# Transformer block: RMS norms, causal attention with distance bias, squared-ReLU MLP

A Trainium2 kernel in raw Bass, and a series of changes to it. Each change is traced through the code, then its result is given.

The kernel runs one transformer block over 256 tokens as two 128-row blocks, then a last RMS norm, with one instruction stream per engine and semaphores as the only order between engines. Weights stream through the four `raw` slots; ScalarE rounds each half slot into `w_hi` and VectorE puts the remainder into `w_lo`, counted by `hi_done` and `lo_done`, and TensorE multiplies high and low parts in separate passes. Attention is pipelined over four chunks of four heads: while chunk `c` is projected, chunk `c - 1` passes through scores, softmax, values and the transposed output `oT`. `mix` and `mix_last` accumulate the output projection over k = 0 to 7 in the `ACC` banks, `residual` adds it to `h_sb`, and the MLP repeats the scheme over 16 chunks with `up`, a squared ReLU and `down`. Each norm sums squares into `stat`, takes a root on ScalarE and a reciprocal on VectorE, and leaves scaled rows in `y_sb` for transposition or for the final store.

## The inputs

The reference program's inputs, by name, type and shape:

~~~text
x: float32 [1, 256, 1024]
rel_bias: float32 [32, 16]
norm_mix: float32 [1, 1024]
norm_mlp: float32 [1, 1024]
mlp_up: float32 [1, 1024, 4096]
mlp_down: float32 [1, 4096, 1024]
a_w_in: float32 [1, 1024, 3072]
a_w_out: float32 [1, 1024, 1024]
b_w_in: float32 [0, 1024, 1280]
b_sinks: float32 [0, 16]
b_w_out: float32 [0, 1024, 1024]
c_w_in: float32 [0, 1024, 1864]
c_kv_norm: float32 [0, 256]
c_w_uk: float32 [0, 256, 16, 64]
c_w_uv: float32 [0, 256, 16, 64]
c_w_out: float32 [0, 1024, 1024]
final_norm: float32 [1024]
~~~

## The kernel

This version passes the check below.

~~~python
from contextlib import ExitStack
import numpy as np
import concourse.bass as bass
from concourse import mybir
F32 = mybir.dt.float32
F32R = mybir.dt.float32r
ALU = mybir.AluOpType
ACT = mybir.ActivationFunctionType
P = 128
D = 1024
T = 256
TB = T // P
KB = D // P
HEADS = 16
DH = D // HEADS
PAIRS = HEADS // 2
F = 4 * D
CW = 256
CHUNKS_IN = D // CW
CHUNKS_OUT = D // CW
CHUNKS_UP = F // CW
CE = D * CW // P
HALF = CE // 2
SLOTS = 4
OUT0 = 3 * CHUNKS_IN
MLP0 = OUT0 + CHUNKS_OUT
UNITS = 6
BUCKETS = 32
MAX_DIST = 128
BV = P + T
EPS = 1e-6
MASKED = 3.0e38
SCALE = DH ** -0.5
HI, LO = 0, 1
def shape_constants():
    dist = T - 1 - np.arange(BV)
    n = np.maximum(dist, 0)
    exact = BUCKETS // 2
    large = exact + (np.log(np.maximum(n, 1) / exact) / np.log(MAX_DIST / exact) * (BUCKETS - exact)).astype(np.int64)
    bucket = np.where(n < exact, n, np.minimum(large, BUCKETS - 1))
    onehot = (np.arange(BUCKETS)[:, None] == bucket[None, :]) & (dist >= 0)[None, :]
    fill = np.broadcast_to(np.where(dist < 0, MASKED, 0.0), (HEADS, BV))
    return {
        "identity": np.eye(P, dtype=np.float32),
        "bucket_onehot": onehot.astype(np.float32),
        "causal_fill": np.ascontiguousarray(fill, dtype=np.float32),
    }
def build(nc, x, rel_bias, norm_mix, norm_mlp, mlp_up, mlp_down, w_in, w_out, final_norm,
          identity, bucket_onehot, causal_fill, out):
    x_rows = x[0].rearrange("(b p) d -> b p d", p=P)
    out_rows = out[0].rearrange("(b p) d -> b p d", p=P)
    w_in_v = w_in[0].rearrange("(k p) n -> p k n", p=P)
    w_out_v = w_out[0].rearrange("(k p) n -> p k n", p=P)
    up_v = mlp_up[0].rearrange("(k p) n -> p k n", p=P)
    down_v = mlp_down[0].rearrange("(k p) n -> p k n", p=P)
    bias_dram = nc.dram_tensor("bias_by_distance", [HEADS, BV], F32, kind="Internal").ap()
    with ExitStack() as ctx:
        def sb(name, shape, dt=F32):
            return ctx.enter_context(nc.sbuf_tensor(name, shape, dt))
        def sem(name):
            return ctx.enter_context(nc.semaphore(name))
        h_sb = sb("h_sb", [P, TB, D])
        y_sb = sb("y_sb", [P, TB, D])
        yT = sb("yT", [P, KB, 2, T], F32R)
        raw = sb("raw", [P, SLOTS, CE])
        w_hi = sb("w_hi", [P, SLOTS, CE], F32R)
        w_lo = sb("w_lo", [P, SLOTS, CE], F32R)
        qT = sb("qT", [P, 2, T])
        kT = sb("kT", [P, 2, T])
        v_sb = sb("v_sb", [P, TB, D])
        bias_sb = sb("bias_sb", [P, 4, T])
        probs = sb("probs", [P, 4, 3 * P])
        pT = sb("pT", [P, 4, 3 * P])
        o_sb = sb("o_sb", [P, 2, TB, P])
        oT = sb("oT", [P, PAIRS, 2, T], F32R)
        negmax = sb("negmax", [P, 2, 4])
        rowsum = sb("rowsum", [P, 2, 4])
        rinv = sb("rinv", [P, 2, 4])
        part = sb("part", [P, 2, T])
        z_sb = sb("z_sb", [P, 2, T])
        s_sb = sb("s_sb", [P, 2, T])
        hT = sb("hT", [P, 2, 2, 2, T], F32R)
        gain = sb("gain", [P, D])
        ones = sb("ones", [1, P])
        ident = sb("ident", [P, P])
        rel_sb = sb("rel_sb", [BUCKETS, HEADS])
        onehot_sb = sb("onehot_sb", [BUCKETS, BV])
        fill_sb = sb("fill_sb", [HEADS, BV])
        bv_sb = sb("bv_sb", [HEADS, BV])
        stat = sb("stat", [P, 6, 5])
        SS0, SS1, PART_VAR, SD, RSTD = range(5)
        bank = [ctx.enter_context(nc.psum_tensor(f"bank{i}", [P, 512], F32)) for i in range(8)]
        UNIT = [0, 1]
        SCORE = [2, 3, 4, 5]
        PV, OTB = 6, 7
        GAIN = [2, 3]
        BIAS = 2
        ACC = [[0, 1], [2, 3]]
        UP = [4, 5]
        NORM = [[4, 5], [6, 7]]
        raw_full = [sem(f"raw_full{i}") for i in range(SLOTS)]
        x_loaded = [sem(f"x_loaded{i}") for i in range(TB)]
        ident_loaded, tables_loaded = sem("ident_loaded"), sem("tables_loaded")
        gain_first, gain_next, bias_loaded = sem("gain_first"), sem("gain_next"), sem("bias_loaded")
        bias_summed, bias_vec, bias_stored = sem("bias_summed"), sem("bias_vec"), sem("bias_stored")
        raw_first, gain_spread, ones_made = sem("raw_first"), sem("gain_spread"), sem("ones_made")
        raw_free, scores_seen = sem("raw_free"), sem("scores_seen")
        hi_done, lo_done = sem("hi_done"), sem("lo_done")
        ss_early, ss_late, var_done, sd_done = sem("ss_early"), sem("ss_late"), sem("var_done"), sem("sd_done")
        rstd_done, y_done = sem("rstd_done"), sem("y_done")
        yt_done, yhi_done, ylo_done = sem("yt_done"), sem("yhi_done"), sem("ylo_done")
        unit_done, v_ready, part_done, qk_ready = sem("unit_done"), sem("v_ready"), sem("part_done"), sem("qk_ready")
        scores_done, biased, exp_done = sem("scores_done"), sem("biased"), sem("exp_done")
        pt_done, pt_ready = sem("pt_done"), sem("pt_ready")
        rinv_done, pv_done, o_ready = sem("rinv_done"), sem("pv_done"), sem("o_ready")
        ot_done, othi_done, ot_ready = sem("ot_done"), sem("othi_done"), sem("ot_ready")
        mix_done, wout_used, h_done = sem("mix_done"), sem("wout_used"), sem("h_done")
        up_done, upart_done, z_done = sem("up_done"), sem("upart_done"), sem("z_done")
        s_done, hhi_done, hT_ready = sem("s_done"), sem("hhi_done"), sem("hT_ready")
        down_done, mlp_done, h2_done = sem("down_done"), sem("mlp_done"), sem("h2_done")
        out_ready, stored = sem("out_ready"), sem("stored")
        block = ctx.enter_context(nc.Block())
        def cols(slot_tensor, slot):
            return slot_tensor[:, slot, :].rearrange("p (k n) -> p k n", k=KB)
        def rows(slot_tensor, slot):
            return slot_tensor[:, slot, :].rearrange("p (k n) -> p k n", k=2)
        @block.sync
        def _(sp):
            def load(slot, src, split):
                if split is not None:
                    sp.wait_ge(lo_done, split)
                    sp.sem_inc(raw_free, 1)
                n = CE // src.shape[1]
                nc.sync.dma_start(raw[:, slot, :].rearrange("p (k n) -> p k n", n=n), src
                                  ).then_inc(raw_full[slot], 16)
            nc.sync.dma_start(h_sb[:, 0, :], x_rows[0]).then_inc(x_loaded[0], 16)
            nc.sync.dma_start(gain[0:1, :], norm_mix).then_inc(gain_first, 16)
            nc.sync.dma_start(ident[:], identity).then_inc(ident_loaded, 16)
            nc.sync.dma_start(cols(raw, 0)[:, 0:4, :], w_in_v[:, 0:4, 2 * D:2 * D + CW]).then_inc(raw_first, 16)
            nc.sync.dma_start(h_sb[:, 1, :], x_rows[1]).then_inc(x_loaded[1], 16)
            nc.sync.dma_start(cols(raw, 0)[:, 4:8, :], w_in_v[:, 4:8, 2 * D:2 * D + CW]).then_inc(raw_full[0], 16)
            load(1, w_in_v[:, :, 0:CW], None)
            load(2, w_in_v[:, :, D:D + CW], None)
            load(3, w_out_v[:, 6:8, :], None)
            with sp.Fori(1, CHUNKS_IN) as c:
                for slot, base in enumerate((2 * D, 0, D)):
                    load(slot, w_in_v[:, :, bass.ds(c * CW + base, CW)], 6 * c - 4 + 2 * slot)
            for q in range(3):
                load(q, w_out_v[:, 2 * q:2 * q + 2, :], 2 * (OUT0 + q - 3 + 1))
            with sp.Fori(0, CHUNKS_UP // 2) as i:
                for r in range(2):
                    load(2 * r, up_v[:, :, bass.ds(i * 2 * CW + r * CW, CW)], 8 * i + 26 + 4 * r)
                    load(2 * r + 1, down_v[:, bass.ds(i * 4 + 2 * r, 2), :], 8 * i + 28 + 4 * r)
            for tb in range(TB):
                for b in range(2):
                    own = slice(b * 512, (b + 1) * 512)
                    sp.wait_ge(out_ready, 2 * tb + b + 1)
                    nc.sync.dma_start(out_rows[tb][:, own], y_sb[:, tb, own]).then_inc(stored, 16)
            sp.wait_ge(stored, 16 * 2 * TB)
            sp.wait_ge(bias_stored, 16)
        @block.gpsimd
        def _(pool):
            nc.gpsimd.dma_start(rel_sb[:], rel_bias).then_inc(tables_loaded, 16)
            nc.gpsimd.dma_start(onehot_sb[:], bucket_onehot).then_inc(tables_loaded, 16)
            nc.gpsimd.dma_start(fill_sb[:], causal_fill).then_inc(tables_loaded, 16)
            pool.wait_ge(bias_vec, 1)
            nc.gpsimd.dma_start(bias_dram, bv_sb[:]).then_inc(bias_stored, 16)
            pool.wait_ge(bias_stored, 16)
            def tiles(a):
                src = bass.AP(tensor=bias_dram.tensor, offset=bias_dram.offset + a * (4 * BV),
                              ap=[[1, P], [BV, 4], [1, T]])
                nc.gpsimd.dma_start(bias_sb[:], src).then_inc(bias_loaded, 16)
            tiles(0)
            pool.wait_ge(y_done, 2 * TB)
            nc.gpsimd.dma_start(gain[:], norm_mlp.partition_broadcast(P).rearrange("p a d -> p (a d)")
                                ).then_inc(gain_next, 16)
            with pool.Fori(1, CHUNKS_IN) as a:
                pool.wait_ge(biased, 4 * a)
                tiles(a)
            pool.wait_ge(y_done, 4 * TB)
            nc.gpsimd.dma_start(gain[:], final_norm.partition_broadcast(P)).then_inc(gain_next, 16)
        @block.tensor
        def _(pe):
            mm = nc.tensor.matmul
            def transposes(norm, tb):
                if norm == 0 and tb == 0:
                    pe.wait_ge(ident_loaded, 16)
                for b in range(2):
                    pe.wait_ge(y_done, 2 * (norm * TB + tb) + b + 1)
                    for k in range(4):
                        last = nc.tensor.transpose(bank[NORM[tb][b]][:, k * P:(k + 1) * P],
                                                   y_sb[:, tb, (4 * b + k) * P:(4 * b + k + 1) * P], ident[:])
                    last.then_inc(yt_done, 1)
            def v_unit(c, tb, first):
                if not first:
                    pe.wait_ge(lo_done, 6 * c + 2)
                    pe.wait_ge(qk_ready, 4 * c - 1 + tb)
                wh, wl = cols(w_hi, 0), cols(w_lo, 0)
                acc = bank[UNIT[tb]][:, 0:CW]
                tok = slice(tb * P, (tb + 1) * P)
                for k in range(KB):
                    if first and k % 4 == 0:
                        pe.wait_ge(ylo_done, 2 * tb + k // 4 + 1)
                        if k and tb == 0:
                            transposes(0, 1)
                        pe.wait_ge(lo_done, k // 4 + 1)
                    mm(acc, yT[:, k, HI, tok], wh[:, k, :], start=(k == 0), stop=False)
                    mm(acc, yT[:, k, HI, tok], wl[:, k, :], start=False, stop=False)
                    last = mm(acc, yT[:, k, LO, tok], wh[:, k, :], start=False, stop=(k == KB - 1))
                last.then_inc(unit_done, 1)
            def qk_unit(c, u):
                slot = u // 2
                pe.wait_ge(lo_done, 6 * c + 2 * slot + 2)
                if u < 4:
                    pe.wait_ge(v_ready, 2 * c + u - 1)
                else:
                    pe.wait_ge(qk_ready, 4 * c + u - 3)
                feature_unit(bank[UNIT[u % 2]], slot, u % 2).then_inc(unit_done, 1)
            def feature_unit(dst, slot, i):
                wh, wl = cols(w_hi, slot), cols(w_lo, slot)
                own = slice(i * P, (i + 1) * P)
                for k in range(KB):
                    mm(dst[:], wh[:, k, own], yT[:, k, :, :], start=(k == 0), stop=False, skip_group_check=True)
                    last = mm(dst[:, 0:T], wl[:, k, own], yT[:, k, HI, :], start=False, stop=(k == KB - 1),
                              skip_group_check=True)
                return last
            def scores(a, p):
                pe.wait_ge(qk_ready, 4 * a + 3 + p)
                heads = [(bank[SCORE[2 * p + h]], slice(h * DH, (h + 1) * DH)) for h in range(2)]
                for dst, dims in heads:
                    mm(dst[:, 0:P], qT[dims, p, P:T], kT[dims, p, 0:P], start=True, stop=True)
                for dst, dims in heads:
                    mm(dst[:, P:3 * P], qT[dims, p, 0:P], kT[dims, p, :], start=True, stop=True
                       ).then_inc(scores_done, 1)
            def probs_T(a, p):
                for h in range(2):
                    pe.wait_ge(exp_done, 4 * a + 2 * p + h + 1)
                    for b in range(3):
                        last = nc.tensor.transpose(bank[SCORE[2 * p + h]][:, b * P:(b + 1) * P],
                                                   probs[:, 2 * p + h, b * P:(b + 1) * P], ident[:])
                    last.then_inc(pt_done, 1)
            def values(a, p, first):
                if p == 1:
                    pe.wait_ge(o_ready, 2 * a + 1)
                for h in range(2):
                    s = 2 * p + h
                    pe.wait_ge(pt_ready, 4 * a + s + 1)
                    vcol = bass.ds(a * (4 * DH) + s * DH, DH)
                    o0 = bank[PV][:, h * DH:(h + 1) * DH]
                    o1 = bank[PV][:, P + h * DH:P + (h + 1) * DH]
                    mm(o0, pT[:, s, 0:P], v_sb[:, 0, vcol], start=True, stop=True)
                    mm(o1, pT[:, s, P:2 * P], v_sb[:, 0, vcol], start=True, stop=False)
                    last = mm(o1, pT[:, s, 2 * P:3 * P], v_sb[:, 1, vcol], start=False, stop=True)
                last.then_inc(pv_done, 1)
            def out_T(a, p):
                pe.wait_ge(o_ready, 2 * a + p + 1)
                if p == 1:
                    pe.wait_ge(ot_ready, 2 * a + 1)
                for tb in range(TB):
                    last = nc.tensor.transpose(bank[OTB][:, (1 - tb) * P:(2 - tb) * P], o_sb[:, p, tb, :], ident[:])
                last.then_inc(ot_done, 1)
            def accumulate(lhs, slot, r, tb, start, stop, halves=(0, 1)):
                wh, wl = rows(w_hi, slot), rows(w_lo, slot)
                for l, w, first in ((HI, wh, start), (HI, wl, False), (LO, wh, False)):
                    for c in halves:
                        last = mm(bank[ACC[tb][c]][:], lhs(l), w[:, r, c * 512:(c + 1) * 512],
                                  start=first, stop=(stop and l == LO))
                return last
            def mix(tb, k):
                q = k // 2
                pe.wait_ge(lo_done, 2 * (OUT0 + q) + 2)
                pe.wait_ge(ot_ready, k + 1)
                last = accumulate(lambda l: oT[:, k, l, tb * P:(tb + 1) * P], q, k % 2, tb, k == 0, False)
                if tb == 1 and k % 2:
                    last.then_inc(wout_used, 1)
            def mix_last(tb):
                pe.wait_ge(lo_done, 2 * MLP0)
                pe.wait_ge(ot_ready, PAIRS)
                for c in range(2):
                    for k in (PAIRS - 2, PAIRS - 1):
                        last = accumulate(lambda l: oT[:, k, l, tb * P:(tb + 1) * P], 3, k % 2, tb, False,
                                          k == PAIRS - 1, (c,))
                    last.then_inc(mix_done, 1)
            def up(f, par, i):
                pe.wait_ge(lo_done, 4 * f + 2 * MLP0 + 2)
                feature_unit(bank[UP[i]], 2 * par, i).then_inc(up_done, 1)
            def up_first(i, tb):
                pe.wait_ge(lo_done, 2 * MLP0 + 2)
                wh, wl = cols(w_hi, 0), cols(w_lo, 0)
                own = slice(i * P, (i + 1) * P)
                dst = bank[UP[i]][:, tb * T:(tb + 1) * T].rearrange("p (l n) -> p l n", l=2)
                for k in range(KB):
                    if k % 4 == 0:
                        pe.wait_ge(ylo_done, 2 * (TB + tb) + k // 4 + 1)
                    y = yT[:, k, :, tb * P:(tb + 1) * P]
                    mm(dst, wh[:, k, own], y, start=(k == 0), stop=False)
                    last = mm(dst, wl[:, k, own], y, start=False, stop=(k == KB - 1))
                if tb == TB - 1:
                    last.then_inc(up_done, 1)
            def down(f, par, tb, start=False):
                if tb == 0:
                    pe.wait_ge(lo_done, 4 * f + 2 * MLP0 + 4)
                    pe.wait_ge(hT_ready, 2 * f + 2)
                for i in range(2):
                    last = accumulate(lambda l: hT[:, par, i, l, tb * P:(tb + 1) * P], 2 * par + 1, i, tb,
                                      start and i == 0, False)
                return last
            def down_last(tb):
                pe.wait_ge(lo_done, 4 * CHUNKS_UP + 2 * MLP0)
                pe.wait_ge(hT_ready, 2 * CHUNKS_UP)
                for c in range(2):
                    for i in range(2):
                        last = accumulate(lambda l: hT[:, 1, i, l, tb * P:(tb + 1) * P], 3, i, tb, False,
                                          i == 1, (c,))
                    last.then_inc(mlp_done, 1)
            def step(f, par, start=False):
                for i in range(2):
                    pe.wait_ge(z_done, 2 * f + i + 1)
                    up(f + 1, 1 - par, i)
                down(f, par, 0, start)
                down(f, par, 1, start).then_inc(down_done, 1)
            pe.wait_ge(ones_made, 1)
            pe.wait_ge(gain_first, 16)
            for b in range(2):
                last = mm(bank[GAIN[b]][:], ones[:], gain[0:1, b * 512:(b + 1) * 512], start=True, stop=True)
            last.then_inc(gain_spread, 1)
            transposes(0, 0)
            v_unit(0, 0, True)
            v_unit(0, 1, True)
            pe.wait_ge(tables_loaded, 48)
            mm(bank[BIAS][0:HEADS, 0:BV], rel_sb[:], onehot_sb[:], start=True, stop=True).then_inc(bias_summed, 1)
            for u in range(2, UNITS):
                qk_unit(0, u)
            with pe.Fori(1, CHUNKS_IN) as c:
                scores(c - 1, 0)
                v_unit(c, 0, False)
                scores(c - 1, 1)
                v_unit(c, 1, False)
                probs_T(c - 1, 0)
                qk_unit(c, 2)
                values(c - 1, 0, False)
                probs_T(c - 1, 1)
                qk_unit(c, 3)
                values(c - 1, 1, False)
                out_T(c - 1, 0)
                qk_unit(c, 4)
                out_T(c - 1, 1)
                qk_unit(c, 5)
            a = CHUNKS_IN - 1
            scores(a, 0)
            scores(a, 1)
            for k in range(3):
                mix(0, k)
            probs_T(a, 0)
            probs_T(a, 1)
            for k in range(3, 5):
                mix(0, k)
            values(a, 0, False)
            mix(0, 5)
            values(a, 1, False)
            out_T(a, 0)
            mix(1, 0)
            out_T(a, 1)
            mix(1, 1)
            mix_last(0)
            for k in range(2, PAIRS - 2):
                mix(1, k)
            transposes(1, 0)
            mix_last(1)
            for i in range(2):
                up_first(i, 0)
            transposes(1, 1)
            for i in range(2):
                up_first(i, 1)
            step(0, 0, True)
            step(1, 1)
            with pe.Fori(2, CHUNKS_UP - 2, 2) as f:
                step(f, 0)
                step(f + 1, 1)
            f = CHUNKS_UP - 2
            for i in range(2):
                pe.wait_ge(z_done, 2 * f + i + 1)
                up(f + 1, 1, i)
            down(f, 0, 0)
            down_last(0)
            down(f, 0, 1)
            down_last(1)
        @block.scalar
        def _(act):
            def hi(slot, half, count, full, used=None):
                act.wait_ge(raw_full[slot], full)
                if used is not None:
                    act.wait_ge(used[0], used[1])
                part_of = slice(half * HALF, (half + 1) * HALF)
                nc.scalar.copy(w_hi[:, slot, part_of], raw[:, slot, part_of]).then_inc(hi_done, 1)
            def hi_in(c, slot, half):
                hi(slot, half, None, 16 * c + 16, (unit_done, 6 * c - 4 + 2 * slot))
            def hi_mlp(f, par, down, half, used):
                hi(2 * par + down, half, None,
                   (8 * f + 16 * (6 if not (par and down) else 2) - 8 * par), used)
            def norm_square(n, tb, b, ready, signal):
                act.wait_ge(*ready)
                own = slice(b * 512, (b + 1) * 512)
                nc.scalar.activation(y_sb[:, tb, own], h_sb[:, tb, own], ACT.Square,
                                     accum_out=stat[:, TB * n + tb, SS0 + b:SS0 + b + 1]).then_inc(signal, 1)
            def norm_root(n, tb, late):
                i = TB * n + tb
                act.wait_ge(ss_late, i + 1)
                act.wait_ge(var_done, i + 1)
                nc.scalar.activation(stat[:, i, SD:SD + 1], stat[:, i, SS0 + late:SS0 + late + 1], ACT.Sqrt,
                                     scale=1.0 / D, bias=stat[:, i, PART_VAR:PART_VAR + 1]).then_inc(sd_done, 1)
            def yT_hi(n, tb):
                for b in range(2):
                    act.wait_ge(yt_done, 2 * (TB * n + tb) + b + 1)
                    nc.scalar.copy(yT[:, 4 * b:4 * b + 4, HI, tb * P:(tb + 1) * P],
                                   bank[NORM[tb][b]][:].rearrange("p (k n) -> p k n", k=4)).then_inc(yhi_done, 1)
            def v_copy(c, tb):
                act.wait_ge(unit_done, 6 * c + tb + 1)
                nc.scalar.copy(v_sb[:, tb, bass.ds(c * CW, CW)], bank[UNIT[tb]][:, 0:CW]).then_inc(v_ready, 1)
            def qk_part(c, u):
                act.wait_ge(unit_done, 6 * c + u + 1)
                nc.scalar.activation(part[:, u % 2, :], bank[UNIT[u % 2]][:, T:2 * T], ACT.Copy,
                                     scale=-SCALE if u < 4 else 1.0).then_inc(part_done, 1)
            def softmax_exp(a, s):
                act.wait_ge(biased, 4 * a + s + 1)
                p, h = s // 2, s % 2
                for tb, own in ((0, slice(0, P)), (1, slice(P, 3 * P))):
                    last = nc.scalar.activation(probs[:, s, own], probs[:, s, own], ACT.Exp,
                                                bias=negmax[:, p, 2 * tb + h:2 * tb + h + 1], scale=-1.0,
                                                accum_out=rowsum[:, p, 2 * tb + h:2 * tb + h + 1])
                last.then_inc(exp_done, 1)
            def out_hi(a, p):
                act.wait_ge(ot_done, 2 * a + p + 1)
                nc.scalar.copy(oT[:, bass.ds(a * 2 + p, 1), HI, :].rearrange("p a n -> p (a n)"),
                               bank[OTB][:, T - 1::-1]).then_inc(othi_done, 1)
            def up_part(f, i, lo_half=None):
                act.wait_ge(up_done, 2 * f + i + 1)
                if lo_half is None:
                    nc.scalar.copy(part[:, i, :], bank[UP[i]][:, T:2 * T]).then_inc(upart_done, 1)
                else:
                    nc.scalar.copy(part[:, i, :].rearrange("p (b n) -> p b n", b=TB), lo_half).then_inc(upart_done, 1)
            def h_hi(f, par, i):
                act.wait_ge(s_done, 2 * f + i + 1)
                nc.scalar.copy(hT[:, par, i, HI, :], s_sb[:, i, :]).then_inc(hhi_done, 1)
            def step(f, par, last=False):
                for half in range(2):
                    hi_mlp(f + 1, 1 - par, 1, half, (down_done, f) if not isinstance(f, int) or f else (mix_done, 4))
                for i in range(2):
                    up_part(f + 1, i)
                    if not last:
                        hi_mlp(f + 2, par, 0, i, (up_done, 2 * f + 2))
                    h_hi(f + 1, 1 - par, i)
            nc.scalar.preload_act_table(ACT.Sqrt)
            for tb in range(TB):
                norm_square(0, tb, 0, (x_loaded[tb], 16), ss_late)
                norm_root(0, tb, 0)
                if tb == 0:
                    act.wait_ge(raw_first, 16)
                    nc.scalar.copy(w_hi[:, 0, 0:HALF], raw[:, 0, 0:HALF]).then_inc(hi_done, 1)
                else:
                    hi(0, 1, None, 16)
                yT_hi(0, tb)
            nc.scalar.preload_act_table(ACT.Exp)
            for half in range(2):
                hi(1, half, 2 + half, 16)
            hi(2, 0, None, 16)
            v_copy(0, 0)
            hi(2, 1, None, 16)
            v_copy(0, 1)
            hi_in(1, 0, 0)
            qk_part(0, 2)
            hi_in(1, 0, 1)
            qk_part(0, 3)
            hi_in(1, 1, 0)
            qk_part(0, 4)
            hi_in(1, 1, 1)
            qk_part(0, 5)
            with act.Fori(1, CHUNKS_IN) as c:
                a = c - 1
                hi_in(c, 2, 0)
                softmax_exp(a, 0)
                softmax_exp(a, 1)
                hi_in(c, 2, 1)
                v_copy(c, 0)
                softmax_exp(a, 2)
                softmax_exp(a, 3)
                v_copy(c, 1)
                hi_in(c + 1, 0, 0)
                qk_part(c, 2)
                hi_in(c + 1, 0, 1)
                qk_part(c, 3)
                hi_in(c + 1, 1, 0)
                out_hi(a, 0)
                qk_part(c, 4)
                out_hi(a, 1)
                hi_in(c + 1, 1, 1)
                qk_part(c, 5)
            a = CHUNKS_IN - 1
            softmax_exp(a, 0)
            hi(2, 0, None, 16 * 5, (unit_done, 24))
            softmax_exp(a, 1)
            softmax_exp(a, 2)
            hi(2, 1, None, 16 * 5, (unit_done, 24))
            softmax_exp(a, 3)
            nc.scalar.preload_act_table(ACT.Sqrt)
            for half in range(2):
                hi(3, half, None, 16)
            out_hi(a, 0)
            out_hi(a, 1)
            for half in range(2):
                hi_mlp(0, 0, 0, half, (wout_used, 1))
            norm_square(1, 0, 0, (h_done, 1), ss_early)
            norm_square(1, 0, 1, (h_done, 2), ss_late)
            norm_root(1, 0, 1)
            for half in range(2):
                hi_mlp(0, 0, 1, half, (wout_used, 2))
            yT_hi(1, 0)
            hi_mlp(1, 1, 0, 0, (wout_used, 3))
            norm_square(1, 1, 0, (h_done, 3), ss_early)
            norm_square(1, 1, 1, (h_done, 4), ss_late)
            norm_root(1, 1, 1)
            hi_mlp(1, 1, 0, 1, (wout_used, 3))
            yT_hi(1, 1)
            for i in range(2):
                up_part(0, i, bank[UP[i]][:].rearrange("p (b l n) -> p b l n", b=TB, l=2)[:, :, LO, :])
                h_hi(0, 0, i)
            step(0, 0)
            step(1, 1)
            with act.Fori(2, CHUNKS_UP - 2, 2) as f:
                step(f, 0)
                step(f + 1, 1)
            step(CHUNKS_UP - 2, 0, last=True)
            for tb in range(TB):
                norm_square(2, tb, 0, (h2_done, 2 * tb + 1), ss_early)
                norm_square(2, tb, 1, (h2_done, 2 * tb + 2), ss_late)
                norm_root(2, tb, 1)
        @block.vector
        def _(dve):
            v = nc.vector
            def f32(ap):
                return ap.bitcast(F32)
            def lo(slot, half, count):
                dve.wait_ge(hi_done, count + 1)
                own = slice(half * HALF, (half + 1) * HALF)
                v.tensor_tensor(w_lo[:, slot, own], raw[:, slot, own], f32(w_hi[:, slot, own]), ALU.subtract
                                ).then_inc(lo_done, 1)
            def lo_in(c, slot, half):
                lo(slot, half, 6 * c + 2 * slot + half)
            def lo_mlp(f, par, down, half):
                lo(2 * par + down, half, 4 * f + 2 * MLP0 + 2 * down + half)
            def norm_var(n, tb, early, ready):
                i = TB * n + tb
                dve.wait_ge(*ready)
                v.tensor_scalar(stat[:, i, PART_VAR:PART_VAR + 1], stat[:, i, SS0 + early:SS0 + early + 1],
                                1.0 / D, EPS, ALU.mult, ALU.add).then_inc(var_done, 1)
            def norm_rows(n, tb):
                i = TB * n + tb
                dve.wait_ge(sd_done, i + 1)
                v.reciprocal(stat[:, i, RSTD:RSTD + 1], stat[:, i, SD:SD + 1]).then_inc(rstd_done, 1)
                if n:
                    dve.wait_ge(gain_next, 16 * n)
                else:
                    dve.wait_ge(gain_spread, 1)
                dve.wait_ge(rstd_done, i + 1)
                for b in range(2):
                    own = slice(b * 512, (b + 1) * 512)
                    v.scalar_tensor_tensor(y_sb[:, tb, own], h_sb[:, tb, own], stat[:, i, RSTD:RSTD + 1],
                                           gain[:, own] if n else bank[GAIN[b]][:], ALU.mult, ALU.mult
                                           ).then_inc(out_ready if n == 2 else y_done, 1)
            def yT_lo(n, tb):
                for b in range(2):
                    dve.wait_ge(yhi_done, 2 * (TB * n + tb) + b + 1)
                    own = (slice(None), slice(4 * b, 4 * b + 4))
                    v.tensor_tensor(yT[:, 4 * b:4 * b + 4, LO, tb * P:(tb + 1) * P],
                                    bank[NORM[tb][b]][:].rearrange("p (k n) -> p k n", k=4),
                                    f32(yT[:, 4 * b:4 * b + 4, HI, tb * P:(tb + 1) * P]), ALU.subtract
                                    ).then_inc(ylo_done, 1)
            def qk_sum(c, u):
                dve.wait_ge(part_done, 4 * c + u - 1)
                dst = qT[:, u % 2, ::-1] if u < 4 else kT[:, u % 2, :]
                v.scalar_tensor_tensor(dst, bank[UNIT[u % 2]][:, 0:T], -SCALE if u < 4 else 1.0, part[:, u % 2, :],
                                       ALU.mult, ALU.add).then_inc(qk_ready, 1)
            def add_bias(a, s):
                if s == 0:
                    dve.wait_ge(bias_loaded, a * 16 + 16)
                dve.wait_ge(scores_done, 4 * a + s + 1)
                dve.sem_inc(scores_seen, 1)
                p, h = s // 2, s % 2
                for tb, own, bias in ((0, slice(0, P), slice(P, T)), (1, slice(P, 3 * P), slice(0, T))):
                    last = v.tensor_tensor_reduce(probs[:, s, own], bank[SCORE[s]][:, own], bias_sb[:, s, bias],
                                                  1.0, MASKED, ALU.add, ALU.min,
                                                  negmax[:, p, 2 * tb + h:2 * tb + h + 1])
                last.then_inc(biased, 1)
            def pT_copy(a, s):
                dve.wait_ge(pt_done, 4 * a + s + 1)
                v.tensor_copy(pT[:, s, :], bank[SCORE[s]][:, 0:3 * P]).then_inc(pt_ready, 1)
            def sum_inverse(a, p):
                dve.wait_ge(exp_done, 4 * a + 2 * p + 2)
                v.reciprocal(rinv[:, p, :], rowsum[:, p, :]).then_inc(rinv_done, 1)
            def out_rows_(a, p):
                dve.wait_ge(rinv_done, 2 * a + p + 1)
                dve.wait_ge(pv_done, 2 * a + p + 1)
                v.tensor_tensor(o_sb[:, p, :, :].rearrange("p t (h d) -> p (t h) d", h=2),
                                bank[PV][:, 0:T].rearrange("p (s d) -> p s d", s=4),
                                rinv[:, p, :].unsqueeze(2).to_broadcast([P, 4, DH]), ALU.mult).then_inc(o_ready, 1)
            def out_lo(a, p):
                dve.wait_ge(othi_done, 2 * a + p + 1)
                pair = bass.ds(a * 2 + p, 1)
                v.tensor_tensor(oT[:, pair, LO, :].rearrange("p a n -> p (a n)"), bank[OTB][:, T - 1::-1],
                                f32(oT[:, pair, HI, :].rearrange("p a n -> p (a n)")), ALU.subtract
                                ).then_inc(ot_ready, 1)
            def residual(tb, c, done, signal):
                dve.wait_ge(done, 2 * tb + c + 1)
                own = slice(c * 512, (c + 1) * 512)
                v.tensor_tensor(h_sb[:, tb, own], bank[ACC[tb][c]][:], h_sb[:, tb, own], ALU.add).then_inc(signal, 1)
            def up_sum(f, i, hi_half=None):
                dve.wait_ge(upart_done, 2 * f + i + 1)
                if hi_half is None:
                    v.tensor_tensor(z_sb[:, i, :], bank[UP[i]][:, 0:T], part[:, i, :], ALU.add).then_inc(z_done, 1)
                else:
                    v.tensor_tensor(z_sb[:, i, :].rearrange("p (b n) -> p b n", b=TB), hi_half,
                                    part[:, i, :].rearrange("p (b n) -> p b n", b=TB), ALU.add).then_inc(z_done, 1)
                dve.wait_ge(z_done, 2 * f + i + 1)
                v.scalar_tensor_tensor(s_sb[:, i, :], z_sb[:, i, :], 0.0, z_sb[:, i, :], ALU.max, ALU.mult
                                       ).then_inc(s_done, 1)
            def h_lo(f, par, i):
                dve.wait_ge(hhi_done, 2 * f + i + 1)
                v.tensor_tensor(hT[:, par, i, LO, :], s_sb[:, i, :], f32(hT[:, par, i, HI, :]), ALU.subtract
                                ).then_inc(hT_ready, 1)
            def step(f, par, last=False):
                for half in range(2):
                    lo_mlp(f + 1, 1 - par, 1, half)
                for i in range(2):
                    up_sum(f + 1, i)
                    if not last:
                        lo_mlp(f + 2, par, 0, i)
                    h_lo(f + 1, 1 - par, i)
            v.memset(ones[:], 1.0).then_inc(ones_made, 1)
            for tb in range(TB):
                dve.wait_ge(x_loaded[tb], 16)
                v.tensor_tensor_reduce(y_sb[:, tb, 512:D], h_sb[:, tb, 512:D], h_sb[:, tb, 512:D], 1.0, 0.0,
                                       ALU.mult, ALU.add, stat[:, tb, SS1:SS1 + 1]).then_inc(ss_early, 1)
                norm_var(0, tb, 1, (ss_early, tb + 1))
                norm_rows(0, tb)
                lo(0, tb, tb)
                yT_lo(0, tb)
            for half in range(2):
                lo(1, half, 2 + half)
            lo_in(0, 2, 0)
            dve.wait_ge(tables_loaded, 48)
            dve.wait_ge(bias_summed, 1)
            v.scalar_tensor_tensor(bv_sb[:], bank[BIAS][0:HEADS, 0:BV], -1.0, fill_sb[:], ALU.mult, ALU.add
                                   ).then_inc(bias_vec, 1)
            lo_in(0, 2, 1)
            lo_in(1, 0, 0)
            qk_sum(0, 2)
            lo_in(1, 0, 1)
            qk_sum(0, 3)
            lo_in(1, 1, 0)
            qk_sum(0, 4)
            lo_in(1, 1, 1)
            qk_sum(0, 5)
            with dve.Fori(1, CHUNKS_IN) as c:
                a = c - 1
                add_bias(a, 0)
                add_bias(a, 1)
                lo_in(c, 2, 0)
                sum_inverse(a, 0)
                add_bias(a, 2)
                add_bias(a, 3)
                lo_in(c, 2, 1)
                pT_copy(a, 0)
                pT_copy(a, 1)
                lo_in(c + 1, 0, 0)
                sum_inverse(a, 1)
                qk_sum(c, 2)
                out_rows_(a, 0)
                pT_copy(a, 2)
                pT_copy(a, 3)
                lo_in(c + 1, 0, 1)
                qk_sum(c, 3)
                out_rows_(a, 1)
                lo_in(c + 1, 1, 0)
                out_lo(a, 0)
                qk_sum(c, 4)
                out_lo(a, 1)
                lo_in(c + 1, 1, 1)
                qk_sum(c, 5)
            a = CHUNKS_IN - 1
            for s in range(4):
                add_bias(a, s)
                if s % 2:
                    lo(2, s // 2, 2 * (OUT0 + 2) + s // 2)
                    sum_inverse(a, s // 2)
            for s in range(4):
                pT_copy(a, s)
            for half in range(2):
                lo(3, half, 2 * (OUT0 + 3) + half)
            out_rows_(a, 0)
            out_rows_(a, 1)
            out_lo(a, 0)
            out_lo(a, 1)
            for half in range(2):
                lo_mlp(0, 0, 0, half)
            residual(0, 0, mix_done, h_done)
            residual(0, 1, mix_done, h_done)
            norm_var(1, 0, 0, (ss_early, TB + 1))
            norm_rows(1, 0)
            for half in range(2):
                lo_mlp(0, 0, 1, half)
            yT_lo(1, 0)
            residual(1, 0, mix_done, h_done)
            residual(1, 1, mix_done, h_done)
            norm_var(1, 1, 0, (ss_early, TB + 2))
            lo_mlp(1, 1, 0, 0)
            norm_rows(1, 1)
            yT_lo(1, 1)
            lo_mlp(1, 1, 0, 1)
            for i in range(2):
                up_sum(0, i, bank[UP[i]][:].rearrange("p (b l n) -> p b l n", b=TB, l=2)[:, :, HI, :])
                h_lo(0, 0, i)
            step(0, 0)
            step(1, 1)
            with dve.Fori(2, CHUNKS_UP - 2, 2) as f:
                step(f, 0)
                step(f + 1, 1)
            step(CHUNKS_UP - 2, 0, last=True)
            for tb in range(TB):
                residual(tb, 0, mlp_done, h2_done)
                residual(tb, 1, mlp_done, h2_done)
                norm_var(2, tb, 0, (ss_early, 2 * TB + tb + 1))
                norm_rows(2, tb)
_INS = ["x", "rel_bias", "norm_mix", "norm_mlp", "mlp_up", "mlp_down", "a_w_in", "a_w_out", "final_norm"]
def kernel(**inputs):
    import concourse.bacc as _bacc
    from concourse.bass_utils import run_bass_kernel_spmd as _run
    nc = _bacc.Bacc("TRN2", target_bir_lowering=False, num_devices=1)
    arrays, args = {}, []
    for name, a in [(n, np.ascontiguousarray(inputs[n])) for n in _INS] + list(shape_constants().items()):
        arrays[f"in_{name}_dram"] = a
        args.append(nc.dram_tensor(f"in_{name}_dram", a.shape, mybir.dt.from_np(a.dtype), kind="ExternalInput").ap())
    out = nc.dram_tensor("out_0_dram", (1, T, D), F32, kind="ExternalOutput").ap()
    build(nc, *args, out)
    r = _run(nc, [arrays], core_ids=[0])
    return r.results[0]["out_0_dram"]
~~~

## The check

Each version is built for the chip and then run in the instruction-level simulator with its race detector on. The run must end, and the outputs must be finite and agree with the reference within bounds. A version can fail by a data race (a PSUM bank conflict among them), a semaphore race, a deadlock, NaN or inf, wrong values, a read of memory that it has not written, or a refusal by the build. The simulator fills memory that was never written with NaN and refuses most reads of bytes that still belong to an earlier tile.

## Change 1, to the kernel above

~~~diff
--- before.py
+++ after.py
@@ -81,6 +81,7 @@
         s_sb = sb("s_sb", [P, 2, T])
         hT = sb("hT", [P, 2, 2, 2, T], F32R)
         gain = sb("gain", [P, D])
+        squares = sb("squares", [P, 2, 512])
         ones = sb("ones", [1, P])
         ident = sb("ident", [P, P])
         rel_sb = sb("rel_sb", [BUCKETS, HEADS])
@@ -107,6 +108,7 @@
         raw_free, scores_seen = sem("raw_free"), sem("scores_seen")
         hi_done, lo_done = sem("hi_done"), sem("lo_done")
         ss_early, ss_late, var_done, sd_done = sem("ss_early"), sem("ss_late"), sem("var_done"), sem("sd_done")
+        gained = sem("gained")
         rstd_done, y_done = sem("rstd_done"), sem("y_done")
         yt_done, yhi_done, ylo_done = sem("yt_done"), sem("yhi_done"), sem("ylo_done")
         unit_done, v_ready, part_done, qk_ready = sem("unit_done"), sem("v_ready"), sem("part_done"), sem("qk_ready")
@@ -133,8 +135,8 @@
                 n = CE // src.shape[1]
                 nc.sync.dma_start(raw[:, slot, :].rearrange("p (k n) -> p k n", n=n), src
                                   ).then_inc(raw_full[slot], 16)
+            nc.sync.dma_start(gain[0:1, :], norm_mix).then_inc(gain_first, 16)
             nc.sync.dma_start(h_sb[:, 0, :], x_rows[0]).then_inc(x_loaded[0], 16)
-            nc.sync.dma_start(gain[0:1, :], norm_mix).then_inc(gain_first, 16)
             nc.sync.dma_start(ident[:], identity).then_inc(ident_loaded, 16)
             nc.sync.dma_start(cols(raw, 0)[:, 0:4, :], w_in_v[:, 0:4, 2 * D:2 * D + CW]).then_inc(raw_first, 16)
             nc.sync.dma_start(h_sb[:, 1, :], x_rows[1]).then_inc(x_loaded[1], 16)
@@ -177,7 +179,7 @@
             with pool.Fori(1, CHUNKS_IN) as a:
                 pool.wait_ge(biased, 4 * a)
                 tiles(a)
-            pool.wait_ge(y_done, 4 * TB)
+            pool.wait_ge(gained, 2 * TB)
             nc.gpsimd.dma_start(gain[:], final_norm.partition_broadcast(P)).then_inc(gain_next, 16)
         @block.tensor
         def _(pe):
@@ -349,7 +351,7 @@
             a = CHUNKS_IN - 1
             scores(a, 0)
             scores(a, 1)
-            for k in range(3):
+            for k in range(4):
                 mix(0, k)
             probs_T(a, 0)
             probs_T(a, 1)
@@ -553,20 +555,33 @@
                 dve.wait_ge(*ready)
                 v.tensor_scalar(stat[:, i, PART_VAR:PART_VAR + 1], stat[:, i, SS0 + early:SS0 + early + 1],
                                 1.0 / D, EPS, ALU.mult, ALU.add).then_inc(var_done, 1)
-            def norm_rows(n, tb):
+            def gain_rows(n, tb):
+                if tb == 0:
+                    dve.wait_ge(gain_next, 16 * n)
+                for b in range(2):
+                    dve.wait_ge(h_done if n == 1 else h2_done, 2 * tb + b + 1)
+                    own = slice(b * 512, (b + 1) * 512)
+                    v.tensor_tensor(y_sb[:, tb, own], h_sb[:, tb, own], gain[:, own], ALU.mult
+                                    ).then_inc(gained, 1)
+            def scale_rows(n, tb, b):
                 i = TB * n + tb
+                if b == 0:
+                    dve.wait_ge(sd_done, i + 1)
+                    v.reciprocal(stat[:, i, RSTD:RSTD + 1], stat[:, i, SD:SD + 1]).then_inc(rstd_done, 1)
+                    dve.wait_ge(gained, 2 * (i - TB) + 2)
+                    dve.wait_ge(rstd_done, i + 1)
+                own = slice(b * 512, (b + 1) * 512)
+                v.tensor_scalar(y_sb[:, tb, own], y_sb[:, tb, own], stat[:, i, RSTD:RSTD + 1], None, ALU.mult
+                                ).then_inc(out_ready if n == 2 else y_done, 1)
+            def norm_rows(i):
                 dve.wait_ge(sd_done, i + 1)
                 v.reciprocal(stat[:, i, RSTD:RSTD + 1], stat[:, i, SD:SD + 1]).then_inc(rstd_done, 1)
-                if n:
-                    dve.wait_ge(gain_next, 16 * n)
-                else:
-                    dve.wait_ge(gain_spread, 1)
+                dve.wait_ge(gain_spread, 1)
                 dve.wait_ge(rstd_done, i + 1)
                 for b in range(2):
                     own = slice(b * 512, (b + 1) * 512)
-                    v.scalar_tensor_tensor(y_sb[:, tb, own], h_sb[:, tb, own], stat[:, i, RSTD:RSTD + 1],
-                                           gain[:, own] if n else bank[GAIN[b]][:], ALU.mult, ALU.mult
-                                           ).then_inc(out_ready if n == 2 else y_done, 1)
+                    v.scalar_tensor_tensor(y_sb[:, i, own], h_sb[:, i, own], stat[:, i, RSTD:RSTD + 1],
+                                           bank[GAIN[b]][:], ALU.mult, ALU.mult).then_inc(y_done, 1)
             def yT_lo(n, tb):
                 for b in range(2):
                     dve.wait_ge(yhi_done, 2 * (TB * n + tb) + b + 1)
@@ -641,7 +656,7 @@
                 v.tensor_tensor_reduce(y_sb[:, tb, 512:D], h_sb[:, tb, 512:D], h_sb[:, tb, 512:D], 1.0, 0.0,
                                        ALU.mult, ALU.add, stat[:, tb, SS1:SS1 + 1]).then_inc(ss_early, 1)
                 norm_var(0, tb, 1, (ss_early, tb + 1))
-                norm_rows(0, tb)
+                norm_rows(tb)
                 lo(0, tb, tb)
                 yT_lo(0, tb)
             for half in range(2):
@@ -705,15 +720,19 @@
             residual(0, 0, mix_done, h_done)
             residual(0, 1, mix_done, h_done)
             norm_var(1, 0, 0, (ss_early, TB + 1))
-            norm_rows(1, 0)
+            gain_rows(1, 0)
+            scale_rows(1, 0, 0)
+            scale_rows(1, 0, 1)
             for half in range(2):
                 lo_mlp(0, 0, 1, half)
             yT_lo(1, 0)
             residual(1, 0, mix_done, h_done)
             residual(1, 1, mix_done, h_done)
             norm_var(1, 1, 0, (ss_early, TB + 2))
+            gain_rows(1, 1)
+            scale_rows(1, 1, 0)
+            scale_rows(1, 1, 1)
             lo_mlp(1, 1, 0, 0)
-            norm_rows(1, 1)
             yT_lo(1, 1)
             lo_mlp(1, 1, 0, 1)
             for i in range(2):
@@ -729,7 +748,9 @@
                 residual(tb, 0, mlp_done, h2_done)
                 residual(tb, 1, mlp_done, h2_done)
                 norm_var(2, tb, 0, (ss_early, 2 * TB + tb + 1))
-                norm_rows(2, tb)
+                gain_rows(2, tb)
+                scale_rows(2, tb, 0)
+                scale_rows(2, tb, 1)
 _INS = ["x", "rel_bias", "norm_mix", "norm_mlp", "mlp_up", "mlp_down", "a_w_in", "a_w_out", "final_norm"]
 def kernel(**inputs):
     import concourse.bacc as _bacc
~~~

The change splits the later norms into `gain_rows` and `scale_rows`, bases the last `gain` load on `gained`, loads `norm_mix` first, declares `squares`, and lengthens the first `mix(0, k)` loop. Two things are to be checked: whether `norm_square`'s writes to `y_sb` are finished before `gain_rows` writes the same columns, and whether each `k` enters the `mix(0, k)` sum exactly once.

ScalarE runs `norm_square(1, 0, 0, (h_done, 1), ss_early)` and then `norm_square(1, 0, 1, (h_done, 2), ss_late)`. Both write their elementwise squares to `y_sb[:, tb, own]`; `squares` is only declared. VectorE runs `norm_var(1, 0, 0, (ss_early, TB + 1))` and then `gain_rows(1, 0)`. The wait for `ss_early` at 3 covers the Square over columns 0 to 511.

For columns 512 to 1023, `gain_rows` awaits `gain_next` at 16 and `h_done` at 2. The second `residual` raises `h_done` to 2, and that same value merely lets the second Square start. That Square reports on `ss_late`, which reaches VectorE only through `sd_done` in `scale_rows`, after the multiply. Two engines therefore write `y_sb[:, 0, 512:1024]` with no order between them, a data race.

The calls of `mix(0, k)` now take k = 0, 1, 2, 3, then 3, 4, then 5, so k = 3 is added twice to banks 0 and 1. That second fault shows only when outputs are compared; the race is met during the run, at the multiply.

Verdict: it fails with a data race.

Result: the version failed with a data race.

~~~text
RaceCondition: Single-core race (core 0)
WRITE(y_sb) without proper synchronization with prior op WRITE(y_sb) which is Activation instruction #108, but this WRITE is only synchronized with Activation instructions through #107.
Prior Instruction I-1491 : ACT Activation wait:S[h_done]>=2 out=[dt.float32@y_sb_set+512:[[2048, 128], [1, 512]], dt.float32@stat_set+11:[[30, 128], [1, 1]]] in=[dt.float32@h_sb_set+512:[[2048, 128], [1, 512]], 0, 1, 0] func=ActivationFunctionType.Square  update:S[ss_late]++1
Current Instruction I-1942 : DVE TensorTensor wait:S[h_done]>=2 out=[dt.float32@y_sb_set+512:[[2048, 128], [1, 512]]] in=[dt.float32@h_sb_set+512:[[2048, 128], [1, 512]], dt.float32@gain_set+512:[[1024, 128], [1, 512]]] op=AluOpType.mult  update:S[gained]++1
~~~

## Change 2, to the kernel above

~~~diff
--- before.py
+++ after.py
@@ -81,6 +81,7 @@
         s_sb = sb("s_sb", [P, 2, T])
         hT = sb("hT", [P, 2, 2, 2, T], F32R)
         gain = sb("gain", [P, D])
+        squares = sb("squares", [P, 2, 512])
         ones = sb("ones", [1, P])
         ident = sb("ident", [P, P])
         rel_sb = sb("rel_sb", [BUCKETS, HEADS])
@@ -107,6 +108,7 @@
         raw_free, scores_seen = sem("raw_free"), sem("scores_seen")
         hi_done, lo_done = sem("hi_done"), sem("lo_done")
         ss_early, ss_late, var_done, sd_done = sem("ss_early"), sem("ss_late"), sem("var_done"), sem("sd_done")
+        gained = sem("gained")
         rstd_done, y_done = sem("rstd_done"), sem("y_done")
         yt_done, yhi_done, ylo_done = sem("yt_done"), sem("yhi_done"), sem("ylo_done")
         unit_done, v_ready, part_done, qk_ready = sem("unit_done"), sem("v_ready"), sem("part_done"), sem("qk_ready")
@@ -349,12 +351,11 @@
             a = CHUNKS_IN - 1
             scores(a, 0)
             scores(a, 1)
-            for k in range(3):
+            for k in range(4):
                 mix(0, k)
             probs_T(a, 0)
             probs_T(a, 1)
-            for k in range(3, 5):
-                mix(0, k)
+            mix(0, 4)
             values(a, 0, False)
             mix(0, 5)
             values(a, 1, False)
@@ -401,7 +402,7 @@
             def norm_square(n, tb, b, ready, signal):
                 act.wait_ge(*ready)
                 own = slice(b * 512, (b + 1) * 512)
-                nc.scalar.activation(y_sb[:, tb, own], h_sb[:, tb, own], ACT.Square,
+                nc.scalar.activation(squares[:, b, :], h_sb[:, tb, own], ACT.Square,
                                      accum_out=stat[:, TB * n + tb, SS0 + b:SS0 + b + 1]).then_inc(signal, 1)
             def norm_root(n, tb, late):
                 i = TB * n + tb
@@ -553,20 +554,33 @@
                 dve.wait_ge(*ready)
                 v.tensor_scalar(stat[:, i, PART_VAR:PART_VAR + 1], stat[:, i, SS0 + early:SS0 + early + 1],
                                 1.0 / D, EPS, ALU.mult, ALU.add).then_inc(var_done, 1)
-            def norm_rows(n, tb):
+            def gain_rows(n, tb):
+                if tb == 0:
+                    dve.wait_ge(gain_next, 16 * n)
+                for b in range(2):
+                    dve.wait_ge(h_done if n == 1 else h2_done, 2 * tb + b + 1)
+                    own = slice(b * 512, (b + 1) * 512)
+                    v.tensor_tensor(y_sb[:, tb, own], h_sb[:, tb, own], gain[:, own], ALU.mult
+                                    ).then_inc(gained, 1)
+            def scale_rows(n, tb, b):
                 i = TB * n + tb
+                if b == 0:
+                    dve.wait_ge(sd_done, i + 1)
+                    v.reciprocal(stat[:, i, RSTD:RSTD + 1], stat[:, i, SD:SD + 1]).then_inc(rstd_done, 1)
+                    dve.wait_ge(gained, 2 * (i - TB) + 2)
+                    dve.wait_ge(rstd_done, i + 1)
+                own = slice(b * 512, (b + 1) * 512)
+                v.tensor_scalar(y_sb[:, tb, own], y_sb[:, tb, own], stat[:, i, RSTD:RSTD + 1], None, ALU.mult
+                                ).then_inc(out_ready if n == 2 else y_done, 1)
+            def norm_rows(i):
                 dve.wait_ge(sd_done, i + 1)
                 v.reciprocal(stat[:, i, RSTD:RSTD + 1], stat[:, i, SD:SD + 1]).then_inc(rstd_done, 1)
-                if n:
-                    dve.wait_ge(gain_next, 16 * n)
-                else:
-                    dve.wait_ge(gain_spread, 1)
+                dve.wait_ge(gain_spread, 1)
                 dve.wait_ge(rstd_done, i + 1)
                 for b in range(2):
                     own = slice(b * 512, (b + 1) * 512)
-                    v.scalar_tensor_tensor(y_sb[:, tb, own], h_sb[:, tb, own], stat[:, i, RSTD:RSTD + 1],
-                                           gain[:, own] if n else bank[GAIN[b]][:], ALU.mult, ALU.mult
-                                           ).then_inc(out_ready if n == 2 else y_done, 1)
+                    v.scalar_tensor_tensor(y_sb[:, i, own], h_sb[:, i, own], stat[:, i, RSTD:RSTD + 1],
+                                           bank[GAIN[b]][:], ALU.mult, ALU.mult).then_inc(y_done, 1)
             def yT_lo(n, tb):
                 for b in range(2):
                     dve.wait_ge(yhi_done, 2 * (TB * n + tb) + b + 1)
@@ -641,7 +655,7 @@
                 v.tensor_tensor_reduce(y_sb[:, tb, 512:D], h_sb[:, tb, 512:D], h_sb[:, tb, 512:D], 1.0, 0.0,
                                        ALU.mult, ALU.add, stat[:, tb, SS1:SS1 + 1]).then_inc(ss_early, 1)
                 norm_var(0, tb, 1, (ss_early, tb + 1))
-                norm_rows(0, tb)
+                norm_rows(tb)
                 lo(0, tb, tb)
                 yT_lo(0, tb)
             for half in range(2):
@@ -705,15 +719,19 @@
             residual(0, 0, mix_done, h_done)
             residual(0, 1, mix_done, h_done)
             norm_var(1, 0, 0, (ss_early, TB + 1))
-            norm_rows(1, 0)
+            gain_rows(1, 0)
+            scale_rows(1, 0, 0)
+            scale_rows(1, 0, 1)
             for half in range(2):
                 lo_mlp(0, 0, 1, half)
             yT_lo(1, 0)
             residual(1, 0, mix_done, h_done)
             residual(1, 1, mix_done, h_done)
             norm_var(1, 1, 0, (ss_early, TB + 2))
+            gain_rows(1, 1)
+            scale_rows(1, 1, 0)
+            scale_rows(1, 1, 1)
             lo_mlp(1, 1, 0, 0)
-            norm_rows(1, 1)
             yT_lo(1, 1)
             lo_mlp(1, 1, 0, 1)
             for i in range(2):
@@ -729,7 +747,9 @@
                 residual(tb, 0, mlp_done, h2_done)
                 residual(tb, 1, mlp_done, h2_done)
                 norm_var(2, tb, 0, (ss_early, 2 * TB + tb + 1))
-                norm_rows(2, tb)
+                gain_rows(2, tb)
+                scale_rows(2, tb, 0)
+                scale_rows(2, tb, 1)
 _INS = ["x", "rel_bias", "norm_mix", "norm_mlp", "mlp_up", "mlp_down", "a_w_in", "a_w_out", "final_norm"]
 def kernel(**inputs):
     import concourse.bacc as _bacc
~~~

The change splits the later norms into `gain_rows` and `scale_rows`, sends `norm_square`'s elementwise output to `squares`, and moves `mix(0, 3)` ahead of `probs_T`. Two things are to be checked: whether every earlier access to `y_sb` is finished when `gain_rows` overwrites it, and whether the `lo_done` and `ot_ready` counts that `mix(0, 3)` awaits can be reached before `probs_T` runs.

Before `gain_rows(1, tb)`, block `tb` of `y_sb` was written by `tensor_tensor_reduce` and `norm_rows` and read by `transposes(0, tb)`. `norm_var` awaits the reduce on `ss_early`, and PE awaits the row writes on `y_done`. VectorE's own `yT_lo(0, 1)` awaits `yhi_done` at 4, which ScalarE raises only after `yt_done` at 4. That increment sits on the last of four transposes, and PE matmuls, transposes among them, finish in order (the Trainium skill, "TensorE: Matmul & The Clock Gate"). For n = 2, `yT_lo(1, 1)` awaits `yhi_done` at 8 in the same chain. ScalarE's squares go to `squares`, so no other writer is left. Each half of `squares` is rewritten only after `norm_root` for the block before has awaited `ss_late` and `var_done`. `scale_rows` awaits `gained` at 2, 4, 6 and 8 before its in-place multiply.

`mix(0, 3)` has q = 1 and awaits `lo_done` at 2 * (12 + 1) + 2 = 28 and `ot_ready` at 4. VectorE raises `lo_done` 10 times before its loop over `c` and 6 times in each of three trips, making 28; `out_lo` brings `ot_ready` to 6. `probs_T(a, 0)` feeds none of these. The calls cover k = 0 to 3, 4, 5, and `mix_last(0)` covers 6 and 7.

Verdict: it passes the check.

Result: the version passed the check.

## Change 3, to the kernel above

~~~diff
--- before.py
+++ after.py
@@ -349,7 +349,7 @@
             a = CHUNKS_IN - 1
             scores(a, 0)
             scores(a, 1)
-            for k in range(3):
+            for k in range(4):
                 mix(0, k)
             probs_T(a, 0)
             probs_T(a, 1)
~~~

The change lengthens the `mix(0, k)` loop before `probs_T` from three iterations to four and leaves the later `mix` calls as they were. Two things are to be checked: whether the `lo_done` and `ot_ready` counts awaited by `mix(0, 3)` can be reached at its new place, and whether each `k` is added to the `ACC[0]` banks exactly once.

`mix(0, 3)` has `q = k // 2` = 1, so it awaits `lo_done` at 2 * (12 + 1) + 2 = 28 and `ot_ready` at 4. VectorE raises `lo_done` 10 times before its loop over `c` and 6 times in each of the three trips, which makes 28. `out_lo` raises `ot_ready` twice per trip, which makes 6. `scores(a, 1)` just before awaits `qk_ready` at 16, raised by the last line of that loop, so both counts are reached without `probs_T(a, 0)` and PE does not stall.

The first loop now calls k = 0, 1, 2, 3. After `probs_T(a, 1)` stands `for k in range(3, 5):`, which calls 3 and 4; then come `mix(0, 5)` and `mix_last(0)` with 6 and 7. So k = 3 appears twice. `accumulate` gets `start` from `k == 0`, so the second pass adds to banks 0 and 1 instead of overwriting them.

The product of `oT` block 3 with its rows of `w_out` is counted double for tokens 0 to 127. `residual(0, 0, mix_done, h_done)` and its partner carry it into `h_sb`, and those output rows are wrong.

Verdict: it gives wrong values.

Result: the version gave wrong values.

~~~text
output 0 (1, 256, 1024): relative error 2.276e-01 (under 2e-2 is asked for); farthest at (0, 8, 730): 9.435072898864746 for -2.0807933807373047
~~~

## Change 4, on top of change 2

~~~diff
--- before.py
+++ after.py
@@ -81,7 +81,7 @@
         s_sb = sb("s_sb", [P, 2, T])
         hT = sb("hT", [P, 2, 2, 2, T], F32R)
         gain = sb("gain", [P, D])
-        squares = sb("squares", [P, 2, 512])
+        squares = sb("squares", [P, 512])
         ones = sb("ones", [1, P])
         ident = sb("ident", [P, P])
         rel_sb = sb("rel_sb", [BUCKETS, HEADS])
@@ -135,8 +135,8 @@
                 n = CE // src.shape[1]
                 nc.sync.dma_start(raw[:, slot, :].rearrange("p (k n) -> p k n", n=n), src
                                   ).then_inc(raw_full[slot], 16)
+            nc.sync.dma_start(gain[0:1, :], norm_mix).then_inc(gain_first, 16)
             nc.sync.dma_start(h_sb[:, 0, :], x_rows[0]).then_inc(x_loaded[0], 16)
-            nc.sync.dma_start(gain[0:1, :], norm_mix).then_inc(gain_first, 16)
             nc.sync.dma_start(ident[:], identity).then_inc(ident_loaded, 16)
             nc.sync.dma_start(cols(raw, 0)[:, 0:4, :], w_in_v[:, 0:4, 2 * D:2 * D + CW]).then_inc(raw_first, 16)
             nc.sync.dma_start(h_sb[:, 1, :], x_rows[1]).then_inc(x_loaded[1], 16)
@@ -179,7 +179,7 @@
             with pool.Fori(1, CHUNKS_IN) as a:
                 pool.wait_ge(biased, 4 * a)
                 tiles(a)
-            pool.wait_ge(y_done, 4 * TB)
+            pool.wait_ge(gained, 2 * TB)
             nc.gpsimd.dma_start(gain[:], final_norm.partition_broadcast(P)).then_inc(gain_next, 16)
         @block.tensor
         def _(pe):
@@ -402,7 +402,7 @@
             def norm_square(n, tb, b, ready, signal):
                 act.wait_ge(*ready)
                 own = slice(b * 512, (b + 1) * 512)
-                nc.scalar.activation(squares[:, b, :], h_sb[:, tb, own], ACT.Square,
+                nc.scalar.activation(squares[:], h_sb[:, tb, own], ACT.Square,
                                      accum_out=stat[:, TB * n + tb, SS0 + b:SS0 + b + 1]).then_inc(signal, 1)
             def norm_root(n, tb, late):
                 i = TB * n + tb
@@ -558,7 +558,6 @@
                 if tb == 0:
                     dve.wait_ge(gain_next, 16 * n)
                 for b in range(2):
-                    dve.wait_ge(h_done if n == 1 else h2_done, 2 * tb + b + 1)
                     own = slice(b * 512, (b + 1) * 512)
                     v.tensor_tensor(y_sb[:, tb, own], h_sb[:, tb, own], gain[:, own], ALU.mult
                                     ).then_inc(gained, 1)
~~~

The change shrinks `squares` to one 512-column buffer, drops the `h_done`/`h2_done` wait from `gain_rows`, bases the last `gain` load on `gained`, and loads `norm_mix` first. Two things are to be checked: whether successive `norm_square` writes to `squares` are ordered, and whether both halves of `h_sb` written by `residual` are complete before `gain_rows` reads them.

For the first norm, `norm_root(0, 0, 0)` awaits `ss_late` at 1, so the Square for block 0 has finished before the Square for block 1 writes `squares[:]`. For the second norm, `norm_square(1, 0, 0, (h_done, 1), ss_early)` is followed directly by `norm_square(1, 0, 1, (h_done, 2), ss_late)`, and both write the same 512 columns. The second awaits only `h_done` at 2, raised by `residual(0, 1, mix_done, h_done)`, which does not depend on `ss_early` at 3. Queue order does not replace that wait: back-to-back ACTIVATEs overlap by about 93 ns (the Trainium skill, "ScalarE: Activation LUTs"). The two writes race. A chip's results would not suffer from this overlap, since `squares` is only written and the sums go to separate `stat` columns.

`gain_rows` reads the first half of `h_sb` behind `ss_early` at 3, which follows `h_done` at 1. Its second half has no wait behind `residual(0, 1, mix_done, h_done)`, a second race. That multiply stands behind `norm_var` and the first multiply, while the second Square needs only `h_done` at 2 and its place behind the first Square in ScalarE's queue, so `squares` is met first.

Verdict: it fails with a data race.

Result: the version failed with a data race.

~~~text
RaceCondition: Single-core race (core 0)
WRITE(squares) without proper synchronization with prior op WRITE(squares) which is Activation instruction #107, but this WRITE is only synchronized with Activation instructions through #106.
Prior Instruction I-1481 : ACT Activation wait:S[h_done]>=1 out=[dt.float32@squares_set:[[512, 128], [1, 512]], dt.float32@stat_set+10:[[30, 128], [1, 1]]] in=[dt.float32@h_sb_set:[[2048, 128], [1, 512]], 0, 1, 0] func=ActivationFunctionType.Square  update:S[ss_early]++1
Current Instruction I-1483 : ACT Activation wait:S[h_done]>=2 out=[dt.float32@squares_set:[[512, 128], [1, 512]], dt.float32@stat_set+11:[[30, 128], [1, 1]]] in=[dt.float32@h_sb_set+512:[[2048, 128], [1, 512]], 0, 1, 0] func=ActivationFunctionType.Square  update:S[ss_late]++1
~~~

## Change 5, on top of change 2

~~~diff
--- before.py
+++ after.py
@@ -135,8 +135,8 @@
                 n = CE // src.shape[1]
                 nc.sync.dma_start(raw[:, slot, :].rearrange("p (k n) -> p k n", n=n), src
                                   ).then_inc(raw_full[slot], 16)
+            nc.sync.dma_start(gain[0:1, :], norm_mix).then_inc(gain_first, 16)
             nc.sync.dma_start(h_sb[:, 0, :], x_rows[0]).then_inc(x_loaded[0], 16)
-            nc.sync.dma_start(gain[0:1, :], norm_mix).then_inc(gain_first, 16)
             nc.sync.dma_start(ident[:], identity).then_inc(ident_loaded, 16)
             nc.sync.dma_start(cols(raw, 0)[:, 0:4, :], w_in_v[:, 0:4, 2 * D:2 * D + CW]).then_inc(raw_first, 16)
             nc.sync.dma_start(h_sb[:, 1, :], x_rows[1]).then_inc(x_loaded[1], 16)
@@ -179,7 +179,7 @@
             with pool.Fori(1, CHUNKS_IN) as a:
                 pool.wait_ge(biased, 4 * a)
                 tiles(a)
-            pool.wait_ge(y_done, 4 * TB)
+            pool.wait_ge(gained, 2 * TB)
             nc.gpsimd.dma_start(gain[:], final_norm.partition_broadcast(P)).then_inc(gain_next, 16)
         @block.tensor
         def _(pe):
@@ -351,7 +351,7 @@
             a = CHUNKS_IN - 1
             scores(a, 0)
             scores(a, 1)
-            for k in range(4):
+            for k in range(3):
                 mix(0, k)
             probs_T(a, 0)
             probs_T(a, 1)
~~~

The change loads `norm_mix` before the first rows of `x`, bases the last `gain` load on `gained`, and shortens the first `mix(0, k)` loop to three iterations. Two things are to be checked: whether `gained` at `2 * TB` covers every read of `gain` that must precede its overwrite, and whether the `mix(0, k)` calls together with `mix_last(0)` cover every `k` once.

`gain_rows(1, 0)` and `gain_rows(1, 1)` each read `gain` in two multiplies and raise `gained` by 2, so 4 = `2 * TB` arrives when all four reads are finished. `gain_rows(2, 0)` awaits `gain_next` at 32, which the last load itself supplies, so no later multiply can fill the count early. `scale_rows` reads only `y_sb` and `stat`. The overwrite of `gain` is ordered. The reordered `norm_mix` and `x` loads keep their own semaphores, `gain_first` and `x_loaded[0]`.

The first loop now calls `mix(0, k)` for k = 0, 1, 2. In the version it starts from, the line after `probs_T(a, 1)` is the single call `mix(0, 4)`, followed later by `mix(0, 5)`, and `mix_last(0)` takes 6 and 7. That is 0, 1, 2, 4, 5, 6, 7: seven of the eight blocks.

Nothing stalls, since `wout_used` is raised only by calls with `tb == 1`, and those are unchanged. Banks 0 and 1 simply lack the product of `oT` block 3 with its 128 rows of `w_out`, so tokens 0 to 127 get wrong values in `h_sb` and in the output.

Verdict: it gives wrong values.

Result: the version gave wrong values.

~~~text
output 0 (1, 256, 1024): relative error 2.851e-01 (under 2e-2 is asked for); farthest at (0, 113, 987): 5.007641315460205 for 21.737043380737305
~~~

## Change 6, on top of change 2

~~~diff
--- before.py
+++ after.py
@@ -135,8 +135,8 @@
                 n = CE // src.shape[1]
                 nc.sync.dma_start(raw[:, slot, :].rearrange("p (k n) -> p k n", n=n), src
                                   ).then_inc(raw_full[slot], 16)
+            nc.sync.dma_start(gain[0:1, :], norm_mix).then_inc(gain_first, 16)
             nc.sync.dma_start(h_sb[:, 0, :], x_rows[0]).then_inc(x_loaded[0], 16)
-            nc.sync.dma_start(gain[0:1, :], norm_mix).then_inc(gain_first, 16)
             nc.sync.dma_start(ident[:], identity).then_inc(ident_loaded, 16)
             nc.sync.dma_start(cols(raw, 0)[:, 0:4, :], w_in_v[:, 0:4, 2 * D:2 * D + CW]).then_inc(raw_first, 16)
             nc.sync.dma_start(h_sb[:, 1, :], x_rows[1]).then_inc(x_loaded[1], 16)
@@ -179,7 +179,7 @@
             with pool.Fori(1, CHUNKS_IN) as a:
                 pool.wait_ge(biased, 4 * a)
                 tiles(a)
-            pool.wait_ge(y_done, 4 * TB)
+            pool.wait_ge(gained, 2 * TB)
             nc.gpsimd.dma_start(gain[:], final_norm.partition_broadcast(P)).then_inc(gain_next, 16)
         @block.tensor
         def _(pe):
~~~

The change issues the `norm_mix` load before the first `x` load, and makes the last `gain` load wait for `gained` instead of `y_done`. Two things are to be checked: whether `gained` at `2 * TB` means that every read of the `norm_mlp` values in `gain` is finished, and whether each consumer of the two reordered loads waits on that load's own semaphore.

The `norm_mlp` values in `gain` are read only by the multiplies in `gain_rows(1, 0)` and `gain_rows(1, 1)`, two each, and every multiply raises `gained` by 1 on completion. The count therefore stands at 4 = `2 * TB` when the last read is done. The next multiplies belong to `gain_rows(2, 0)`, which awaits `gain_next` at 32; the first broadcast load gives 16 and the last one gives the other 16, so they cannot raise `gained` early. No circle forms either, because, of the two broadcast loads, the first four multiplies await just the one that brings `gain_next` to 16. `scale_rows` reads `y_sb` and `stat`, so it has no claim on `gain`.

The `norm_mix` row raises `gain_first`, and PE runs `pe.wait_ge(gain_first, 16)` before its `ones` matmuls. The first rows of `x` raise `x_loaded[0]`, awaited at 16 by ScalarE through `norm_square` and by VectorE through `dve.wait_ge(x_loaded[tb], 16)`. No consumer relies on which DMA was issued first. The later overwrite of row 0 of `gain` still awaits `y_done` at 4, behind `gain_spread`, so PE has finished reading it.

Verdict: it passes the check.

Result: the version passed the check.
